# A change to a kernel

A Trainium2 kernel in raw Bass. Each change is traced through the code before it is run; then its result is given, and at the end why.

## The inputs

From the reference program:

~~~python
D_MODEL = 1024
BATCH = 1
SEQ = 256
DEPTH = 2
HEAD_DIM = 64
N_Q_A = 16
N_KV_A = 2
GROUP_A = N_Q_A // N_KV_A
WINDOW = 128
BLOCK = 128
N_H_B = 16
ROT_DIM = HEAD_DIM // 4
ROPE_THETA = 500000.0
D_FF = -(-8 * D_MODEL // (3 * 256)) * 256
N_MIXERS = 2
N_A = (DEPTH + 1) // 2
N_B = DEPTH // 2
QKV_A = (N_Q_A + 2 * N_KV_A) * HEAD_DIM
QKV_B = 3 * N_H_B * HEAD_DIM
EPS = 1e-6
DEPTH_2 = 1
D_MIX = D_MODEL
D_A = D_MIX // 2
D_B = D_MIX - D_A
N_HEADS_A = 8
HEAD_DIM_A = D_A // N_HEADS_A
N_GROUPS_B = 8
GROUP_DIM_B = D_B // N_GROUPS_B
CHUNK = 128
CONV_WIDTH = 31
D_IN = 2 * D_A + 2 * D_B
D_FF_2 = -(-8 * D_MODEL // (3 * 256)) * 256
N_MOD = 6
_drawn_inputs = setup_inputs
def setup_inputs(seed=0):
    out = dict(first_inputs(seed))
    for name, value in second_inputs(seed + 1).items():
        if name != "x":
            out[name + "_2"] = value
    return out
def setup_inputs(seed=0):
    import zlib
    import numpy as np
    out = dict(_drawn_inputs(seed))
    spreads = {}
    factors = {'ada_b': 3.793,
     'norm1_g': 4.121,
     'q_norm_a': 8.0,
     'k_norm_a': 8.0,
     'sinks_a': 6.178,
     'b_in_2': 6.057,
     'a_ln_g_2': 18.811,
     'a_ln_b_2': 43.473,
     'b_conv_b_2': 4.953,
     'b_gn_g_2': 7.866,
     'b_gn_b_2': 40.211,
     'out_norm_a_g_2': 3.547,
     'out_norm_b_g_2': 2.994,
     'a_spatial_b_2': 4.201,
     'norm2_g_2': 4.137,
     'ada_f_b_2': 2.717}
    for name, (base, spread) in spreads.items():
        noise = np.random.default_rng([zlib.crc32(name.encode()), seed]).standard_normal(out[name].shape)
        drawn = base * np.exp(spread * noise) if base else spread * noise
        out[name] = __import__('jax').numpy.asarray(drawn.astype(out[name].dtype))
    for name, factor in factors.items():
        out[name] = (out[name] * factor).astype(out[name].dtype)
    return out
~~~

## The kernel

This version passes the check below. Parts that the changes do not touch are left out, as marked.

~~~python
from contextlib import ExitStack
import numpy as np
import concourse.bass as bass
from concourse import mybir
F32 = mybir.dt.float32
F32R = mybir.dt.float32r
BF16 = mybir.dt.bfloat16
I32 = mybir.dt.int32
ALU = mybir.AluOpType
ACT = mybir.ActivationFunctionType
AX_X = mybir.AxisListType.X
P = 128
D = 1024
T = 256
KT = D // P
HD = 64
# ... lines 17 to 32 left out
def starts(counts):
    at, out = 0, {}
    for name, n in counts:
        out[name] = at
        at += n
    return out
STICK_UNITS = [[9], [10], [11], [12], [], [13], [], [14], [], [15], [], [], [], [], [], []]
U0 = starts(UNITS)
BD = starts(BANKS)
GU_BLOCKS = [(11, range(6)), (24, range(6)), (35, range(5))]
DN_BLOCKS = [17, 30, None]
# ... lines 44 to 49 stand in the diff
QA_GROUPS = [[0], [1, 2, 3, 4], [5, 6, 7, 8]]
QA_ROWS = [8, 0, 1, 2, 3, 4, 5, 6, 7]
# ... lines 52 to 56 left out
COL = starts(ROWS)
# ... lines 58 to 61 left out
def row_pieces():
    out = []
    for name, n in ROWS:
        r = 0
        while r < n:
            at = COL[name] + r
            k = min(n - r, P - at % P)
            out.append((name, r, k, at // P, at % P))
            r += k
# ... lines 71 to 77 stand in the diff
T0 = starts(TEMP)
T_W = sum(n for _, n in TEMP)
C_INVF, C_ROPE, C_KEEP, C_EPS, C_HALFPI, C_ONE = range(6)
def constants():
    k = np.zeros((P, K_W), np.float32)
    t = np.zeros((P, T_W), np.float32)
    tril = np.tril(np.ones((P, P), np.float32))
# ... lines 85 to 87 left out
    rot = np.zeros((P, P), np.float32)
    for base in (0, HD):
# ... lines 90 to 97 left out
    inv = np.power(np.float32(THETA), -np.arange(half, dtype=np.float32) * np.float32(2.0) / np.float32(ROT))
    c = k[:, K0["cols"]:]
    for base in (0, HD):
        c[base:base + half, C_INVF] = inv
        c[base + half:base + ROT, C_INVF] = inv
        c[base:base + ROT, C_ROPE] = 1.0
    c[:, C_KEEP] = 1.0 - c[:, C_ROPE]
# ... lines 105 to 110 stand in the diff
    t[:, T0["mask_a"]:T0["mask_a"] + 3 * P] = np.concatenate([causal, window, causal], 1)
    t[:, T0["mask_b"]:T0["mask_b"] + P] = np.where(i >= j, NEG, 0.0)
    return k, t, tril
def two_pi_parts():
    parts, left = [], 2 * np.pi
    for bits in (6, 15, 24):
        q = np.floor(left * 2.0 ** bits) / 2.0 ** bits
# ... lines 118 to 122 left out
def build(nc, a, out):
    ctx = ExitStack()
    with ctx:
        def sb(name, shape, dt=F32, stack=ctx):
            return stack.enter_context(nc.sbuf_tensor(name, shape, dt))
        def ps(name, shape):
            return ctx.enter_context(nc.psum_tensor(name, shape, F32))
        def sem(name):
            return ctx.enter_context(nc.semaphore(name))
# ... lines 132 to 134 left out
        ADA = sb("ADA", [P, 2, 4, 512])
        ACC = sb("ACC", [P, 2, 512])
        X = sb("X", [P, KT, T])
        XH = sb("XH", [P, KT, T], F32R)
        XL = sb("XL", [P, KT, T], F32R)
        TMP = sb("TMP", [P, KT, T])
        CONST = sb("CONST", [P, K_W])
# ... lines 142 to 147 stand in the diff
        IDB = sb("IDB", [P, P], BF16)
        MASKA = sb("MASKA", [P, 3 * P], BF16)
        MASKB = sb("MASKB", [P, P], BF16)
        s1 = ExitStack()
        with s1:
# ... lines 153 to 163 left out
            QA = sb("QA", [P, 9, T], F32, s1)
# ... lines 165 to 170 left out
            QN = sb("QN", [P, 4, T], F32, s1)
# ... lines 172 to 176 left out
        s2 = ExitStack()
        with s2:
            QB = sb("QB", [P, KT, T], F32, s2)
            KB = sb("KB", [P, KT, T], F32, s2)
            VB = sb("VB", [P, 2, D], F32, s2)
            ZP = sb("ZP", [P, 3, 384], F32, s2)
            AZ = sb("AZ", [P, 3, 384], F32, s2)
            SP = sb("SP", [P, 3, 384], F32, s2)
            AB = sb("AB", [P, 2, 384], F32, s2)
            OH = sb("OH", [P, KT // 2, T], F32R, s2)
            OL = sb("OL", [P, KT // 2, T], F32R, s2)
        s3 = ExitStack()
        with s3:
            WSP = sb("WSP", [P, 8, P], F32, s3)
            TRIL = sb("TRIL", [P, P], F32, s3)
            WT = sb("WT", [P, 8, P], F32, s3)
# ... lines 193 to 212 left out
        EARLY = [ADA[:, :, :, :].rearrange("p h t n -> p (h t) n")] + [
            RAW[:, s0:s0 + 2, :].rearrange("p s (t n) -> p (s t) n", n=512) for s0 in (0, 2)] + [ADA3[:, :, :]]
        M = ps("M", [P, 8, T])
# ... lines 216 to 222 stand in the diff
            return CONST[:, K0[name]:K0[name] + n]
        def cc(i):
            return CONST[:, K0["cols"] + i:K0["cols"] + i + 1]
        def vc(name, i, n=1):
            return VC[:, COL[name] + i:COL[name] + i + n]
        def mod(layer, chunk, i, n=1):
            at = layer * 48 + chunk * 8 + i
            return MOD[:, at:at + n]
        IDENT, ROTM, BLK, ONES, TNEG, ONEG = (kc(n) for n in ("ident", "rot", "blk", "ones", "tneg", "oneg"))
        XTOK = TMP[:, :, :].rearrange("p (m a) t -> p m (a t)", m=2)
        landed = [sem(f"landed{i}") for i in range(4)]
# ... lines 234 to 240 stand in the diff
        silu_ready, midf_ready, midh_ready, mid_ready = (sem(n) for n in ("silu_ready", "midf_ready", "midh_ready", "mid_ready"))
        crows_in, const_in, early_rows_in, late_rows_in, x_in, pos_in, misc_in = (
            sem(n) for n in ("crows_in", "const_in", "early_rows_in", "late_rows_in", "x_in", "pos_in", "misc_in"))
        c_turned, cond_ready, rows_turned, vc_ready, x_turned = (sem(n) for n in ("c_turned", "cond_ready", "rows_turned", "vc_ready", "x_turned"))
        masks_ready, ang_v, ang_s, trig_ready, sink_ready, gain_ready = (
            sem(n) for n in ("masks_ready", "ang_v", "ang_s", "trig_ready", "sink_ready", "gain_ready"))
        qa_sq, qa_gain, qa_ssq, qa_std, qa_rs, qa_spread, qa_n, qa_rot, qa_c, qa_t2, qa_q, ks_t, ks_ready, v_turn, v_turned, va_ready = (
            sem(n) for n in ("qa_sq", "qa_gain", "qa_ssq", "qa_std", "qa_rs", "qa_spread", "qa_n", "qa_rot", "qa_c", "qa_t2", "qa_q", "ks_t", "ks_ready", "v_turn", "v_turned", "va_ready"))
        sa_s, sa_m, sa_mr, sa_nm, sa_d, sa_p, sa_e, sa_t, sa_r, sa_pn, sa_tr, sa_ptc, sa_o = (
            sem(n) for n in ("sa_s", "sa_m", "sa_mr", "sa_nm", "sa_d", "sa_p", "sa_e", "sa_t", "sa_r", "sa_pn", "sa_tr", "sa_ptc", "sa_o"))
        qb_ev, sb_z, sb_zp, sb_az, sb_ex, sb_ln, sb_sp, sb_e, sb_a, sb_o = (
            sem(n) for n in ("qb_ev", "sb_z", "sb_zp", "sb_az", "sb_ex", "sb_ln", "sb_sp", "sb_e", "sb_a", "sb_o"))
        mx_in, mx_tril, mx_wt_t, mx_wt, mx_pad, mx_sg, mx_y0, cv_c, dg_ready, dg_used, cv_ready, ug_ready = (
            sem(n) for n in ("mx_in", "mx_tril", "mx_wt_t", "mx_wt", "mx_pad", "mx_sg", "mx_y0", "cv_c", "dg_ready", "dg_used", "cv_ready", "ug_ready"))
        v_x, v_g, v_mu, v_c, v_s2, v_sd, v_rs, v_n, v_b = (sem(n) for n in ("v_x", "v_g", "v_mu", "v_c", "v_s2", "v_sd", "v_rs", "v_n", "v_b"))
        gn_mu, gn_c, gn_sq, gn_var, gn_std, gn_rs, gn_spread, gn_n, yb_ready = (
            sem(n) for n in ("gn_mu", "gn_c", "gn_sq", "gn_var", "gn_std", "gn_rs", "gn_spread", "gn_n", "yb_ready"))
        sp_done, ya_t, ya_ready = sem("sp_done"), sem("ya_t"), sem("ya_ready")
        on_sq, on_ssq, on_std, on_rs, on_spread, on_t = (sem(n) for n in ("on_sq", "on_ssq", "on_std", "on_rs", "on_spread", "on_t"))
        xo_ready, o_turned, o_copied, o_stored = (sem(n) for n in ("xo_ready", "o_turned", "o_copied", "o_stored"))
# ... lines 261 to 274 left out
        def acc_slot(b):
            return b % 2 if b < len(EARLY) else 0
        def load_rows(engine, tiles, loaded):
            for name, r, n, tile, at in row_pieces():
# ... lines 279 to 281 left out
                if name in ("q_norm_a", "k_norm_a"):
                    for h in range(2):
                        engine.dma_start(VROWS[at:at + 1, tile, HD * h:HD * h + HD], src).then_inc(loaded, 16)
# ... lines 285 to 291 left out
                engine.dma_start(VROWS[at:at + n, tile, :], view[r:r + n, :]).then_inc(loaded, 16)
        block = ctx.enter_context(nc.Block())
        @block.sync
        def _(sp):
# ... lines 296 to 326 left out
            def load_down(layer, base, k, row, i=0):
                rows = [row, row + 1]
# ... lines 329 to 333 left out
            def feed_forward(layer):
# ... lines 335 to 348 left out
                base, b0 = U0[f"dn{layer}"], DN_BLOCKS[layer]
# ... lines 350 to 404 left out
        def _(pool):
            pool.wait_ge(x_in, 16)
            pool.dma_start(CTMP[:, :], a["temp"]).then_inc(misc_in, 16)
            for h in range(2):
                pool.dma_start(SINK[:, h, :], a["sinks_a"][0].partition_broadcast(P)).then_inc(misc_in, 16)
            load_rows(pool, LATE_ROWS, late_rows_in)
            pool.wait_ge(w_used, U0["w_in"])
            pool.dma_start(WSP[:, :, :], a["a_spatial_w_2"][0].rearrange("h t s -> t h s")).then_inc(mx_in, 16)
            pool.dma_start(TRIL[:, :], a["tril"]).then_inc(mx_in, 16)
            for e in range(2):
                pool.dma_start(BSB[HD * e:HD * e + HD, :, :],
                               a["a_spatial_b_2"][0].rearrange("(j e) t -> e j t", e=2)[e].partition_broadcast(HD)).then_inc(mx_in, 16)
            pool.dma_start(LNG[:, :], a["a_ln_g_2"][0].partition_broadcast(P)).then_inc(mx_in, 16)
            pool.dma_start(LNB[:, :], a["a_ln_b_2"][0].partition_broadcast(P)).then_inc(mx_in, 16)
            pool.dma_start(BV[:, :], a["b_in_2"][0, DA:2 * DA].partition_broadcast(P)).then_inc(mx_in, 16)
        @block.scalar
        def _(act):
            act.dma_start(CONST[:, :], a["kept"]).then_inc(const_in, 16)
            act.dma_start(POSI[:, :], a["positions"][0].partition_broadcast(P)).then_inc(pos_in, 16)
            def high(base, k, i=0):
# ... lines 425 to 429 left out
            def wait_tile(stage, group, n, last_unit):
                if n < 2:
                    act.wait_ge(bank_done, BD[stage] + group + 1)
                else:
                    act.wait_ge(w_used, last_unit + 1)
            def norm(n, before=None):
# ... lines 436 to 440 left out
                act.activation(STD[:, :], AUX[:, 0, 0:2], ACT.Sqrt, bias=cc(C_EPS)).then_inc(std_ready, 1)
# ... lines 442 to 450 left out
            def feed_forward(layer):
# ... lines 452 to 456 left out
                def product_highs(i, g):
                    for n in range(2):
                        act.wait_ge(midf_ready, i * 4 + m0 + 2 * g + n + 1)
                        act.activation(MHF[:, bass.ds((i * 4 + 2 * g + n) * T, T)], TMP[:, 4 + 2 * g + n, :], ACT.Copy).then_inc(midh_ready, 1)
# ... lines 461 to 492 left out
            def columns(tiles):
                for r in tiles:
                    n = ROWS_IN_TILE[r]
                    turned = AUX[:, 2 + r // 2, (r % 2) * P:(r % 2) * P + n]
# ... lines 497 to 508 left out
            def qa_take(i):
# ... lines 510 to 519 left out
                rows = QA[:, 8, :] if i == 0 else QN[:, i % 4, :]
# ... lines 521 to 584 left out
            def qb_copy(g):
                if g % 3 < 2:
                    dst, at = (QB, KB)[g % 3], 4 * (g // 3)
# ... lines 588 to 591 left out
                else:
                    for m in range(2):
# ... lines 594 to 597 left out
                        at = 512 * (g // 3)
# ... lines 599 to 675 left out
            act.activation(GSTD[:, :], AUX[:, 5, 0:16], ACT.Sqrt, bias=cc(C_EPS)).then_inc(gn_std, 1)
# ... lines 677 to 719 left out
        def _(dve):
            GAINS = [("norm1_g", 0), ("norm2_g", 0), ("norm1_g", 8), ("norm2_g", 8), ("norm1_g_2", 0),
# ... lines 722 to 726 left out
            def ada_sum(b, second, i=0, rows=range(KT)):
                for kt in rows:
                    w = EARLY[b if b < len(EARLY) else 0][:, kt, :]
                    scale = COND[:, KT * second + kt:KT * second + kt + 1]
                    if b < len(EARLY):
                        if kt % 4 == 0:
                            dve.wait_ge(early_landed[b][kt // 4], 16)
# ... lines 734 to 741 stand in the diff
                        dve.tensor_scalar(acc, w, scale, None, ALU.mult).then_inc(a_chain, 1)
                    else:
# ... lines 744 to 753 stand in the diff
                else:
                    dve.wait_ge(w_used, last_unit + 1)
            def add_tile(layer, chunk, j, mods):
                if j == 0:
                    dve.wait_ge(mod_ready, mods)
                dve.scalar_tensor_tensor(out=X[:, j, :], in0=M[:, j, :], scalar=mod(layer, chunk, j), in1=X[:, j, :],
                                         op0=ALU.mult, op1=ALU.add).then_inc(x_ready, 1)
            def norm(n):
                dve.wait_ge(mod_ready, MODS_BY_NORM[n])
# ... lines 763 to 766 left out
                name, at = GAINS[n]
                dve.scalar_tensor_tensor(out=COEF[:, :], in0=mod(n // 2, 3 * (n % 2) + 1, 0, KT), scalar=1.0,
                                         in1=vc(name, at, KT), op0=ALU.add, op1=ALU.mult).then_inc(coef_ready, 1)
# ... lines 770 to 774 left out
                for j in range(KT + 2):
# ... lines 776 to 778 left out
                    if j >= 2 and n < 6:
                        q = j - 2
                        dve.wait_ge(hh_ready, KT * fill + q + 1)
                        dve.scalar_tensor_tensor(out=XL[:, q, :], in0=TMP[:, q, :], scalar=mod(n // 2, 3 * (n % 2), q),
                                                 in1=XH[:, q, :], op0=ALU.add, op1=ALU.subtract).then_inc(xin_ready, 1)
            def feed_forward(layer, before):
                base, m0 = U0[f"gu{layer}"], FT * layer
                b0, steps = GU_BLOCKS[layer]
# ... lines 787 to 794 left out
                def product_lows(i, g):
                    for n in range(2):
                        m = i * 4 + (2 * g + n)
                        dve.wait_ge(midh_ready, m + m0 + 1)
                        at = bass.ds(m * T, T)
                        dve.tensor_tensor(MLF[:, at], TMP[:, 4 + 2 * g + n, :], MHF[:, at], ALU.subtract).then_inc(mid_ready, 1)
# ... lines 801 to 806 left out
                ada_sum(b0, int(b0 >= 24))
                with dve.Fori(1, 5) as i:
# ... lines 809 to 815 stand in the diff
                    products(i - 1, 1)
                    low(base, 3, i)
                    product_lows(i - 1, 1)
                    ada_sum(b0, second, i, rows=range(4, 8))
# ... lines 820 to 826 stand in the diff
                products(4, 1)
                low(base, 1)
                product_lows(4, 1)
                if 5 in steps:
                    ada_sum(b0 + 5, second)
                products(5, 0)
                product_lows(5, 0)
                b0 = DN_BLOCKS[layer]
                with dve.Fori(0, 2) as i:
# ... lines 836 to 849 stand in the diff
                        dve.wait_ge(bank_done, BD[f"dn{layer}"] + j // 2 + 1)
                    else:
# ... lines 852 to 866 left out
            dve.tensor_scalar(A1, A0, float(1 / (2 * np.pi)), ROUND, ALU.mult, ALU.add).then_inc(ang_v, 1)
            dve.wait_ge(ang_v, 3)
            dve.tensor_scalar(A2, A1, -ROUND, None, ALU.add).then_inc(ang_v, 1)
            for q, part in enumerate(two_pi_parts()):
                dve.wait_ge(ang_v, 4 + q)
                src, dst = (A0, A1) if q % 2 == 0 else (A1, A0)
                dve.scalar_tensor_tensor(out=dst, in0=A2, scalar=-part, in1=src, op0=ALU.mult, op1=ALU.add).then_inc(ang_v, 1)
# ... lines 874 to 886 left out
            dve.tensor_scalar(COS[:, :], COS[:, :], cc(C_ROPE), cc(C_KEEP), ALU.mult, ALU.add).then_inc(trig_ready, 1)
# ... lines 888 to 899 left out
            def qa_rope(i):
# ... lines 901 to 908 left out
                dve.tensor_tensor(QT2[:, i % 2, :], AUX[:, 4, :], SIN[:, :], ALU.mult).then_inc(qa_t2, 1)
            def qa_add(i):
                dve.wait_ge(qa_t2, i + 1)
                dve.tensor_tensor(QA[:, QA_ROWS[i], :], QA[:, QA_ROWS[i], :], QT2[:, i % 2, :], ALU.add).then_inc(qa_q, 1)
# ... lines 913 to 932 left out
            def query_roots(b):
                at = 4 * (b % 4)
                return QRS[:, 1 + b // 4, at:at + 4].rearrange("p (k e) -> p e k", e=2)
            def sa_max(b):
# ... lines 937 to 940 left out
                for blk, lo, hi in ((0, 0, P), (1, P, 3 * P)):
                    dve.reduce_max(SM[:, p, 0, blk:4:2], MB[:, 2 - 2 * p:4 - 2 * p, lo:hi], AX_X).then_inc(sa_m, 1)
# ... lines 943 to 958 left out
                dve.tensor_tensor(small(2), sink, small(1), ALU.add).then_inc(sa_d, 1)
            def sa_divide(b):
# ... lines 961 to 965 left out
                dve.tensor_tensor(SM[:, p, 4, :], RS_SUM[:, p, :], SM[:, p, 3, :], ALU.add).then_inc(sa_t, 1)
# ... lines 967 to 978 left out
            for b in range(8):
# ... lines 980 to 985 left out
                if b % 2 == 0 and b > 0:
                    ada_bias(5 + b // 2)
                half = KT // 2 * (b % 2)
                ada_sum(6 + b // 2, 0, rows=range(half, half + KT // 2))
                attn_low(1, b)
                if b in (1, 3, 5):
                    low(U0["wo_a"], (b + 1) // 2)
            ada_bias(9)
# ... lines 994 to 1000 stand in the diff
            def sb_abs(h):
# ... lines 1002 to 1007 left out
                dve.scalar_tensor_tensor(out=AZ[:, h % 3, :], in0=ZP[:, h % 3, :], scalar=-2.0, in1=z,
                                         op0=ALU.mult, op1=ALU.add).then_inc(sb_az, 1)
            def sb_plus(h):
# ... lines 1011 to 1013 left out
                dve.tensor_tensor(SP[:, h % 3, :], ZP[:, h % 3, :], AZ[:, h % 3, :], ALU.add).then_inc(sb_sp, 1)
            low(base, 0)
            low(base, 1)
            add_down(0)
# ... lines 1018 to 1030 stand in the diff
            sb_plus(0)
            for h in range(16):
                if h + 1 < 16:
# ... lines 1034 to 1041 stand in the diff
                    attn_low(4, (h - 2) // 2)
                if h + 2 < 16:
# ... lines 1044 to 1049 left out
            low(base, 1)
            add_down(1)
# ... lines 1052 to 1058 stand in the diff
            low(base, 4)
            low(base, 5)
            for j in range(4):
                dve.wait_ge(mx_sg, j + 1)
                wait_tile("w_in", 1, j, base + 3)
                dve.scalar_tensor_tensor(out=Y0[:, j, CONV - 1:], in0=M[:, 4 + j, :], scalar=vc("b_in_2", 8 + j), in1=SG[:, j, :],
# ... lines 1065 to 1070 stand in the diff
                return Y0[:, j, at], VC[:, bass.ds(k * 4 + w, 1)]
            def taps(lo, hi):
                with dve.Fori(lo, hi) as k:
                    for j in range(4):
                        src, w = tap(k, j)
                        dve.wait_ge(cv_c, k * 4 + (j - 3 - 4 * PE_TAPS))
                        dve.scalar_tensor_tensor(out=CV[:, j, :], in0=src, scalar=w, in1=CV[:, j, :],
                                                 op0=ALU.mult, op1=ALU.add).then_inc(cv_c, 1)
            dve.wait_ge(mx_pad, 1)
            dve.wait_ge(mx_y0, 4)
            for j in range(4):
                src, w = tap(PE_TAPS, j)
                dve.tensor_scalar(CV[:, j, :], src, w, vc("b_conv_b_2", j), ALU.mult, ALU.add).then_inc(cv_c, 1)
            taps(PE_TAPS + 1, CONV)
            ada_sum(MIX_BLOCK, 1)
            for j in range(4):
                dve.wait_ge(dg_used, 4 * PE_TAPS - 2 + 2 * (j // 2))
                dve.wait_ge(cv_c, 4 * (CONV - PE_TAPS))
                dve.tensor_tensor(CV[:, j, :], CV[:, j, :], AUX[:, j, :], ALU.add).then_inc(cv_ready, 1)
            for j in range(4):
# ... lines 1091 to 1097 stand in the diff
                else:
                    dve.wait_ge(w_used, base + 6)
                dve.tensor_tensor(VX[:, m, :], MB[:, m, :], BV[:, :], ALU.add).then_inc(v_x, 1)
# ... lines 1101 to 1108 left out
            for j in range(4):
                dve.wait_ge(gn_spread, j // 2 + 1)
                dve.tensor_tensor(CV[:, j, :], CV[:, j, :], AUX[:, j, :], ALU.mult).then_inc(gn_n, 1)
# ... lines 1112 to 1118 left out
            for m in range(2):
                dve.wait_ge(v_n, m + 1)
                dve.tensor_tensor(VN[:, m, :], VN[:, m, :], LNB[:, :], ALU.add).then_inc(v_b, 1)
# ... lines 1122 to 1135 left out
            for j in range(4):
                dve.wait_ge(sp_done, j // 2 + 1)
                bias = BSB[:, j, :].unsqueeze(1).to_broadcast([P, 2, P])
                dve.tensor_tensor(TMP[:, j, :].rearrange("p (c t) -> p c t", c=2), AUX[:, j, :].rearrange("p (c t) -> p c t", c=2),
                                  bias, ALU.add).then_inc(ya_t, 1)
# ... lines 1141 to 1156 left out
        def _(pe):
# ... lines 1158 to 1161 left out
            def unit(base, k, i, taus, kts, x_of, first, last, by_rows=None, between=None):
# ... lines 1163 to 1168 left out
                for at, (q, n) in enumerate(pairs):
# ... lines 1170 to 1173 left out
                    cols = slice(q * width + col, q * width + col + P)
# ... lines 1175 to 1185 left out
            def group(base, g, st, i=0, fill=None, middle=None, between=None):
                taus = [(4 * st + n, n * P) for n in range(4)]
                unit(base, 2 * g, i, taus, range(0, 4), operand, True, False, fill)
                if fill is not None:
                    pe.wait_ge(xin_ready, KT * fill + KT)
                if middle is not None:
                    middle()
                unit(base, 2 * g + 1, i, taus, range(4, 8), operand, False, True, between=between)
            def early_means(n):
                return [lambda: mean_square(n, 0), lambda: [mean_square(n, 1), mean_square(n, 2)], lambda: mean_square(n, 3)]
            def values(base, k, kts, col, width, outs, first, last):
# ... lines 1197 to 1199 left out
                for m in range(2):
                    for q, kt in enumerate(kts):
                        rows = slice(m * P, m * P + P)
# ... lines 1203 to 1205 left out
                        pe.matmul(outs[m][0], XH[:, kt, rows], wh, start=start, stop=False, skip_group_check=True)
                        pe.matmul(outs[m][0], XL[:, kt, rows], wh, start=False, stop=False, skip_group_check=True)
                        mm = pe.matmul(outs[m][0], XH[:, kt, rows], wl, start=False, stop=ends, skip_group_check=True)
                    if m == 1:
# ... lines 1210 to 1219 stand in the diff
            def mean_square(n, j):
                pe.wait_ge(sq_ready, KT * n + j + 1)
                mm = token_means(AUX[:, 0, 0:2], TMP[:, j, :], ONES[:, 0:1], j == 0, j == KT - 1)
                if j == KT - 1:
                    mm.then_inc(ssq_ready, 1)
            def norm(n, done=0, blocks=()):
# ... lines 1226 to 1230 left out
                spread(AUX[:, 1, :], RSTD, 0).then_inc(rstd_spread, 1)
# ... lines 1232 to 1237 left out
            def spread(out_ap, columns, at, step=1):
                for m in range(2):
                    col = columns[:, at + step * m:at + step * m + 1]
# ... lines 1241 to 1243 left out
            def feed_forward(layer):
                base, m0 = U0[f"gu{layer}"], FT * layer
                b0, steps = GU_BLOCKS[layer]
# ... lines 1247 to 1257 stand in the diff
                def hidden(kt):
                    return MH[:, kt, :], ML[:, kt, :]
                def hidden_at(i, k):
                    def rows(kt):
                        at = bass.ds((i * 8 + kt) * T, T)
                        return MHF[:, at], MLF[:, at]
                    return rows
                pe.wait_ge(midf_ready, m0 + 20)
# ... lines 1266 to 1282 stand in the diff
            def down_unit(base, k, x_of, order, set0_free, first, ending, i=0, between=None, norm_at=None):
                s = slot(base, k)
                pe.wait_ge(l_ready, base + k + 1 + 4 * i)
                for at, n in enumerate(order):
                    if set0_free is not None and n == 0:
                        pe.wait_ge(midf_ready, set0_free)
                    for q in range(2):
                        xh, xl = x_of(2 * k + q)
                        cols = slice(q * D + n * P, q * D + n * P + P)
# ... lines 1292 to 1300 left out
            pe.transpose(AUX[:, 0, 0:2 * KT], CROWS[:, :], IDENT[0:2 * KT, 0:2 * KT]).then_inc(c_turned, 1)
# ... lines 1302 to 1317 left out
            def qa_mean(i):
# ... lines 1319 to 1324 left out
                at = 4 * (i - first)
                token_means(AUX[:, 2 * (g % 2), at:at + 4], QSQ[:, i % 2, :], BLK[:, 0:P:HD], i == first, True).then_inc(qa_ssq, 1)
# ... lines 1327 to 1331 left out
            def qa_turn(i):
# ... lines 1333 to 1339 left out
                pe.matmul(AUX[:, 4, :], ROTM, QN[:, i % 4, :], start=True, stop=True).then_inc(qa_rot, 1)
            def swap_keys():
                pe.wait_ge(qa_q, 1)
                pe.matmul(AUX[:, 4, :], CTMP[:, T0["swap"]:T0["swap"] + P], QA[:, 8, :], start=True, stop=True).then_inc(ks_t, 1)
            pe.wait_ge(l_ready, base + 1)
            for kt in range(KT):
                pe.wait_ge(xin_ready, kt + 1)
                cols = slice(kt * 256, kt * 256 + P)
                three(M[:, 0, :], WH[:, 0, cols], WL[:, 0, cols], *operand(kt), kt == 0, kt == KT - 1)
                cols = slice(kt * 256 + P, kt * 256 + 2 * P)
# ... lines 1350 to 1362 left out
            unit(base, 2, 0, sets[0], range(4, 8), operand, False, True,
                 between=[spread_key_roots, lambda: qa_turn(0), lambda: None])
# ... lines 1365 to 1368 left out
            unit(base, 3, 0, sets[1], range(0, 4), operand, True, False,
                 between=[lambda: None, lambda: [qa_mean(i) for i in range(1, 5)], lambda: qa_turn(1)])
            ada_reduce(5)
            unit(base, 4, 0, sets[1], range(4, 8), operand, False, True,
                 between=[lambda: qa_turn(2), lambda: qa_turn(3), lambda: qa_turn(4)])
            def sa_scores(b):
                for e in range(2):
                    rows = slice(HD * e, HD * e + HD)
# ... lines 1377 to 1382 left out
            def sa_turn(b):
                for e in range(2):
# ... lines 1385 to 1387 left out
                    for blk in range(3):
                        cols = slice(blk * P, blk * P + P)
                        mm = pe.transpose(AB4[:, e, cols], PR[:, b % 2, e, cols], IDENT)
                    mm.then_inc(sa_tr, 1)
            def sa_rows(b):
# ... lines 1393 to 1395 left out
                for e in range(2):
                    pe.wait_ge(sa_ptc, 2 * b + e + 1)
                    rows = slice(HD * e, HD * e + HD)
# ... lines 1399 to 1411 left out
            for b in range(8):
# ... lines 1413 to 1415 left out
                if b % 2 == 0 and b > 0:
                    ada_reduce(5 + b // 2)
# ... lines 1418 to 1424 stand in the diff
                t, rows = h // 2, slice(HD * (h % 2), HD * (h % 2) + HD)
                if h >= 2:
                    pe.wait_ge(sb_a, h - 1)
                bank = AB4[:, 1 + h % 2, :]
                pe.matmul(bank[:, 0:2 * P], KB[rows, t, 0:P], QB[rows, t, :], start=True, stop=False, skip_group_check=True)
                pe.matmul(bank[:, 2 * P:3 * P], KB[rows, t, P:2 * P], QB[rows, t, P:2 * P], start=False, stop=False, skip_group_check=True)
# ... lines 1431 to 1449 left out
            def tiles_of(k, st, kts, tile, first, last):
# ... lines 1451 to 1453 left out
                for q, kt in enumerate(kts):
                    xh, xl = operand(kt)
                    cols = slice(q * 512 + tile * P, q * 512 + tile * P + P)
# ... lines 1457 to 1462 left out
            def rows_of(k, st, q, first):
# ... lines 1464 to 1468 left out
                for n in range(4):
                    cols = slice(q * 512 + n * P, q * 512 + n * P + P)
# ... lines 1471 to 1474 left out
            def value_rows(k, st, kts, m, half, first, last):
# ... lines 1476 to 1478 left out
                rows = slice(m * P, m * P + P)
# ... lines 1480 to 1490 left out
            def project(c):
                k, at = 6 + c // 4, c % 4
# ... lines 1493 to 1501 left out
                else:
                    value_rows(k, 1, kts, at // 2, at % 2, lower, not lower)
            norm(2, 4)
            group(base, 0, 0, 0, 3)
            group(base, 1, 1)
            pe.wait_ge(qb_ev, 4)
            outs = [(MB[:, m, :], True) for m in range(2)]
            values(base, 4, range(0, 4), 0, 512, outs, True, False)
# ... lines 1510 to 1516 stand in the diff
            project(2)
            c = 3
            for h in range(16):
# ... lines 1520 to 1522 left out
                if h == 9:
# ... lines 1524 to 1531 stand in the diff
                        c += 1
                elif h == 8:
# ... lines 1534 to 1553 left out
            group(base, 0, 0, 0, 6)
            pe.wait_ge(mx_tril, 1)
            for h in range(8):
# ... lines 1557 to 1562 stand in the diff
            def two_taps(i, k0, first, last):
                for q in range(DIAGS):
                    j, k = q % 4, q // 4
                    pe.wait_ge(dg_ready, i * DIAGS + (4 * k0 + q + 1))
                    rows = Y0[:, j, bass.ds(i * 2 + (k0 + k), T)] if not isinstance(i, int) else Y0[:, j, k0 + k:k0 + k + T]
                    pe.matmul(AUX[:, j, :], WSP[:, q, :], rows, start=first and k == 0 and j % 2 == 0, stop=last and k == 1,
# ... lines 1569 to 1576 left out
            for j in range(4):
                pe.wait_ge(cv_ready, 2 + 2 * (j // 2))
# ... lines 1579 to 1585 stand in the diff
                mm = token_means(AUX[:, 5, 4 * j:4 * j + 4], TMP[:, 4 + j, :], BLK[:, 0:P:HD], j == 0, True)
            mm.then_inc(gn_var, 1)
# ... lines 1588 to 1658 left out
~~~

## The check

Each version is built for the chip and then run in the instruction-level simulator with its race detector on. The run must end, and the outputs must be finite and agree with the reference within bounds. A version can fail by a data race, a semaphore race, a deadlock, NaN or inf, wrong values, a read of memory that it has not written, or a refusal by the build. The simulator fills memory that was never written with NaN and refuses most reads of bytes that still belong to an earlier tile.

## Change 1, to the kernel above

~~~diff
--- before.py
+++ after.py
@@ -44,6 +44,8 @@
 QKV_B_BLOCKS = [21, 22, 23]
 QKV_B_COLS = [0, 1024, 2048, 512, 1536, 2560]
 MIX_BLOCK = 34
+FOLDED = 10
+FOLDS = [range(b, min(b + 4, 40)) for b in range(FOLDED, 40, 4)]
 MODS_BY_NORM = [4, 10, 16, 22, 28, 34, 40]
 MODS_BY_OUT = [6, 18, 30]
 MODS_BY_DOWN = [12, 24, 36]
@@ -71,7 +73,7 @@
     return [piece for piece in out if piece[0] != "gap"]
 def row_dmas(tiles):
     return sum(2 if name in ("q_norm_a", "k_norm_a") else 1 for name, _, _, tile, _ in row_pieces() if tile in tiles)
-KEPT = [("ident", P), ("rot", P), ("blk", P), ("ones", P), ("tneg", P), ("oneg", P), ("cols", 8)]
+KEPT = [("ident", P), ("rot", P), ("blk", P), ("ones", P), ("tneg", P), ("oneg", P), ("cols", 8), ("sel", 32)]
 TEMP = [("swap", P), ("mask_a", 3 * P), ("mask_b", P)]
 K0 = starts(KEPT)
 K_W = sum(n for _, n in KEPT)
@@ -105,6 +107,7 @@
     c[:, C_EPS] = EPS
     c[:, C_HALFPI] = np.pi / 2
     c[:, C_ONE] = 1.0
+    k[:, K0["sel"]:K0["sel"] + 32] = i % 32 == np.arange(32)[None, :]
     t[:, T0["swap"]:T0["swap"] + P] = (i == (j + HD) % P)
     causal = np.where(j > i, NEG, 0.0)
     window = np.where(j <= i, NEG, 0.0)
@@ -142,6 +145,7 @@
         VC = sb("VC", [P, N_ROWS])
         MOD = sb("MOD", [P, 160])
         COND = sb("COND", [P, 2 * KT])
+        PART = sb("PART", [P, 16 * (40 - FOLDED)])
         COEF = sb("COEF", [P, KT])
         STD = sb("STD", [P, 2])
         RSTD = sb("RSTD", [P, 2])
@@ -216,7 +220,7 @@
         AUX = ps("AUX", [P, 8, T])
         MB = M[:, :, :].rearrange("p (b h) t -> p b (h t)", h=2)
         AB4 = AUX[:, :, :].rearrange("p (b h) t -> p b (h t)", h=2)
-        ADP = AUX[:, 6, 0:4]
+        ADP = AUX[:, 6, 0:16]
         ON_SUMS = [M[:, 1, 0:2], AUX[:, 5, 32:34]]
         ON_SPREAD = [M[:, 0, :], AUX[:, 4, :]]
         def kc(name, n=P):
@@ -234,7 +238,7 @@
         h_ready, l_ready, w_used, bank_done = sem("h_ready"), sem("l_ready"), sem("w_used"), sem("bank_done")
         a_landed = [sem(f"a_landed{i}") for i in range(2)]
         early_landed = [[sem(f"early_landed{i}_{h}") for h in range(2)] for i in range(len(EARLY))]
-        a_chain, acc_red, mod_ready = sem("a_chain"), sem("acc_red"), sem("mod_ready")
+        a_chain, acc_red, mod_ready, acc_turned, part_ready = (sem(n) for n in ("a_chain", "acc_red", "mod_ready", "acc_turned", "part_ready"))
         x_ready, sq_ready, ssq_ready, std_ready = sem("x_ready"), sem("sq_ready"), sem("ssq_ready"), sem("std_ready")
         rstd_ready, rstd_spread, coef_ready, t_ready = (sem(n) for n in ("rstd_ready", "rstd_spread", "coef_ready", "t_ready"))
         hh_ready, xin_ready = sem("hh_ready"), sem("xin_ready")
@@ -734,8 +738,10 @@
                     elif kt % 4 == 0:
                         dve.wait_ge(a_landed[kt // 4], 16 * (b + 1 - len(EARLY)) + 16 * i)
                     acc = ACC[:, acc_slot(b), :]
-                    if kt == 0 and b >= len(EARLY):
-                        dve.wait_ge(acc_red, b + i)
+                    if kt == 0 and b > FOLDED:
+                        dve.wait_ge(acc_turned, b - FOLDED + i)
+                    elif kt == 0 and b >= len(EARLY):
+                        dve.wait_ge(acc_red, b)
                     elif kt == 0 and b >= 2:
                         dve.wait_ge(acc_red, b - 1)
                     if kt == 0:
@@ -744,10 +750,24 @@
                         dve.wait_ge(a_chain, 8 * b + kt + 8 * i)
                         dve.scalar_tensor_tensor(out=acc, in0=w, scalar=scale, in1=acc,
                                                  op0=ALU.mult, op1=ALU.add).then_inc(a_chain, 1)
-            def ada_bias(b, i=0):
-                dve.wait_ge(acc_red, b + 1 + i)
-                at = bass.ds(i * 4 + 4 * b, 4)
-                dve.tensor_tensor(MOD[:, at], ADP, VC[:, at], ALU.add).then_inc(mod_ready, 1)
+                    if kt == KT - 1 and b >= FOLDED:
+                        ada_part(b, i)
+            def ada_part(b, i):
+                turned = ACC[:, 1, :]
+                dve.wait_ge(a_chain, 8 * b + 8 + 8 * i)
+                dve.transpose(turned, ACC[:, 0, :]).then_inc(acc_turned, 1)
+                dve.wait_ge(acc_turned, b - FOLDED + 1 + i)
+                dve.reduce_sum(PART[:, bass.ds(i * 16 + 16 * (b - FOLDED), 16)], turned.rearrange("p (x r) -> p x r", r=32),
+                               AX_X).then_inc(part_ready, 1)
+            def ada_bias(b):
+                dve.wait_ge(acc_red, b + 1)
+                at = slice(4 * b, 4 * b + 4)
+                dve.tensor_tensor(MOD[:, at], ADP[:, 0:4], VC[:, at], ALU.add).then_inc(mod_ready, 1)
+            def fold_bias(f):
+                b, n = FOLDS[f][0], len(FOLDS[f])
+                dve.wait_ge(acc_red, FOLDED + f + 1)
+                at = slice(4 * b, 4 * b + 4 * n)
+                dve.tensor_tensor(MOD[:, at], ADP[:, 0:4 * n], VC[:, at], ALU.add).then_inc(mod_ready, n)
             def wait_tile(stage, group, n, last_unit):
                 if n < 2:
                     dve.wait_ge(bank_done, BD[stage] + group + 1)
@@ -809,7 +829,6 @@
                     low(base, 0, i)
                     low(base, 1, i)
                     products(i - 1, 0)
-                    ada_bias(b0, i - 1)
                     ada_sum(b0, second, i, rows=range(0, 4))
                     product_lows(i - 1, 0)
                     low(base, 2, i)
@@ -820,7 +839,7 @@
                 low(base, 20)
                 low(base, 21)
                 products(4, 0)
-                ada_bias(b0 + 4)
+                fold_bias(3 * layer)
                 product_lows(4, 0)
                 base = U0[f"dn{layer}"]
                 low(base, 0)
@@ -836,14 +855,13 @@
                     low(base, 2, i)
                     low(base, 3, i)
                     if b0 is not None:
-                        ada_bias(b0 - 1, i * 2)
                         ada_sum(b0, layer, i * 2)
                     low(base, 4, i)
                     low(base, 5, i)
                     if b0 is not None:
-                        ada_bias(b0, i * 2)
                         ada_sum(b0 + 1, layer, i * 2)
                 low(base, 10)
+                fold_bias(3 * layer + 1)
             def add_down(layer):
                 for j in range(KT):
                     if j < KT - 2:
@@ -994,7 +1012,6 @@
             ada_sum(10, 0)
             add_out("wo_a", 0, 0)
             def before_ffn_a():
-                ada_bias(10)
                 add_out("wo_a", 0, 1)
             feed_forward(0, before_ffn_a)
             base = U0["qkv_b"]
@@ -1018,13 +1035,11 @@
             norm(2)
             low(base, 2)
             low(base, 3)
-            ada_bias(20)
             ada_sum(21, 0)
             low(base, 4)
             low(base, 5)
             low(base, 6)
             low(base, 7)
-            ada_bias(21)
             sb_abs(0)
             low(base, 8)
             sb_abs(1)
@@ -1034,8 +1049,8 @@
                     sb_plus(h + 1)
                 for u in STICK_UNITS[h - 1] if h else ():
                     low(base, u)
-                if h in (5, 9):
-                    ada_bias(22 + h // 8)
+                if h == 5:
+                    fold_bias(2)
                 if h < 8:
                     ada_sum(22 + h // 4, 0, rows=range(2 * (h % 4), 2 * (h % 4) + 2))
                 if h % 2 == 0 and h >= 2:
@@ -1052,7 +1067,6 @@
             norm(4)
             low(base, 2)
             low(base, 3)
-            ada_bias(33)
             dve.wait_ge(mx_in, 112)
             dve.tensor_tensor(WSP[:, :, :], WSP[:, :, :], TRIL[:, :].unsqueeze(1).to_broadcast([P, 8, P]), ALU.mult).then_inc(mx_tril, 1)
             dve.memset(Y0[:, :, 0:CONV - 1], 0.0).then_inc(mx_pad, 1)
@@ -1065,6 +1079,7 @@
                                          op0=ALU.add, op1=ALU.mult).then_inc(mx_y0, 1)
             low(base, 6)
             low(base, 7)
+            fold_bias(5)
             def tap(k, j):
                 at = bass.ds(k, T) if not isinstance(k, int) else slice(k, k + T)
                 w = COL["b_conv_w_2"] + j
@@ -1091,7 +1106,6 @@
                 dve.wait_ge(gn_mu, j // 2 + 1)
                 dve.tensor_tensor(CV[:, j, :], CV[:, j, :], AUX[:, j, :], ALU.subtract).then_inc(gn_c, 1)
             low(U0["w_out"], 0)
-            ada_bias(MIX_BLOCK)
             for m in range(2):
                 if m == 0:
                     dve.wait_ge(bank_done, BD["w_in"] + 3)
@@ -1210,10 +1224,19 @@
                         mm.then_inc(w_used, 1)
                     elif last and width == 512:
                         mm.then_inc(bank_done, 1)
-            def ada_reduce(b, i=0):
-                pe.wait_ge(a_chain, 8 * b + 8 + 8 * i)
+            def fold_reduce(f):
+                n = len(FOLDS[f])
+                pe.wait_ge(part_ready, FOLDS[f][-1] + 1 - FOLDED)
+                pe.wait_ge(mod_ready, FOLDS[f][0])
+                at = 16 * (FOLDS[f][0] - FOLDED)
+                parts = PART[:, at:at + 16 * n].rearrange("p (x r) -> p r x", r=4)
+                for r in range(4):
+                    mm = pe.matmul(ADP[32 * r:32 * r + 32, 0:4 * n], kc("sel", 32), parts[:, r, :], start=True, stop=True)
+                mm.then_inc(acc_red, 1)
+            def ada_reduce(b):
+                pe.wait_ge(a_chain, 8 * b + 8)
                 if b > 0:
-                    pe.wait_ge(mod_ready, b + i)
+                    pe.wait_ge(mod_ready, b)
                 for j in range(4):
                     mm = pe.matmul(AUX[:, 6, j:j + 1], ACC[:, acc_slot(b), j * P:(j + 1) * P], cc(C_ONE), start=True, stop=True)
                 mm.then_inc(acc_red, 1)
@@ -1247,11 +1270,11 @@
                 norm(2 * layer + 1, 4)
                 group(base, 0, 0, 0, 3 * layer + 2)
                 group(base, 1, 1)
-                ada_reduce(b0)
                 with pe.Fori(1, 5) as i:
                     for g in range(2):
                         pe.wait_ge(midf_ready, i * 4 + m0 + 2 * g - 2)
-                        group(base, g, g, i, middle=(lambda: ada_reduce(b0, i)) if g == 1 else None)
+                        group(base, g, g, i)
+                fold_reduce(3 * layer)
                 pe.wait_ge(midf_ready, m0 + 18)
                 group(base, 10, 0)
                 base = U0[f"dn{layer}"]
@@ -1266,17 +1289,11 @@
                 pe.wait_ge(mid_ready, m0 + 18)
                 down_unit(base, 0, hidden, [4, 5, 6, 7, 0, 1, 2, 3], m0 + 22, True, False)
                 down_unit(base, 1, hidden, range(8), None, False, False)
-                if 5 in steps:
-                    ada_reduce(b0 + 5)
                 pe.wait_ge(mid_ready, m0 + 22)
-                b0 = DN_BLOCKS[layer]
                 with pe.Fori(0, 2) as i:
                     for k in range(2, 6):
                         down_unit(base, k, hidden_at(i, k), range(8), None, False, False, i)
-                        if k == 3 and b0 is not None:
-                            ada_reduce(b0, i * 2)
-                        if k == 5 and b0 is not None:
-                            ada_reduce(b0 + 1, i * 2)
+                fold_reduce(3 * layer + 1)
                 n = 2 * layer + 2
                 down_unit(base, 10, hidden, range(8), None, False, True,
                           between={4: [0], 5: [1], 6: [2, 3]}, norm_at=n)
@@ -1418,7 +1435,7 @@
                 sa_rows(b)
             ada_reduce(9)
             group(U0["wo_a"], 0, 0, 0, 1)
-            group(U0["wo_a"], 1, 1, middle=lambda: ada_reduce(10), between=early_means(1))
+            group(U0["wo_a"], 1, 1, between=early_means(1))
             feed_forward(0)
             base = U0["qkv_b"]
             def sb_scores(h):
@@ -1510,7 +1527,6 @@
             pe.wait_ge(qb_ev, 8)
             sb_scores(0)
             values(base, 5, range(4, 8), 0, 512, outs, False, True)
-            ada_reduce(21)
             sb_scores(1)
             project(0)
             project(1)
@@ -1524,8 +1540,8 @@
                     pe.wait_ge(qb_ev, 20)
                 if h >= 1:
                     sb_rows(h - 1)
-                if h in (4, 8):
-                    ada_reduce(21 + h // 4)
+                if h == 4:
+                    fold_reduce(2)
                 if h < 8:
                     for _ in range(2 if h < 5 else 1):
                         project(c)
@@ -1557,6 +1573,7 @@
                 mm = pe.transpose(AB4[:, h // 4, (h % 4) * P:(h % 4) * P + P], WSP[:, h, :], IDENT)
             mm.then_inc(mx_wt_t, 1)
             group(base, 1, 1)
+            fold_reduce(5)
             pe.wait_ge(mx_wt, 2)
             pe.wait_ge(mx_pad, 1)
             pe.wait_ge(mx_y0, 4)
@@ -1579,7 +1596,6 @@
                 mm = pe.matmul(AUX[:, j, :], BLK, CV[:, j, :], start=True, stop=True, skip_group_check=True)
                 if j % 2 == 1:
                     mm.then_inc(gn_mu, 1)
-            ada_reduce(MIX_BLOCK)
             values(base, 5, range(4, 8), 0, 512, outs, False, True)
             for j in range(4):
                 pe.wait_ge(gn_sq, j + 1)
~~~

### Trace

1. The diff in order.
   - `FOLDED = 10`; `FOLDS` is 10-13, 14-17, 18-21, 22-25, 26-29, 30-33, 34-37, 38-39.
   - `KEPT` gains `sel`, 32 columns, filled by `i % 32 == arange(32)`.
   - `PART` is new, [128, 480] fp32; `ADP` grows to 16 columns of AUX tile 6.
   - Semaphores `acc_turned` and `part_ready` are new.
   - `ada_sum` has new first-row waits and calls `ada_part`. `ada_bias` loses `i`. `fold_bias` is new.
   - Vector queue: loop and single `ada_bias` calls for blocks 10 and up go; `fold_bias` 0 to 7 come in.
   - Tensor queue: `fold_reduce` is new; `ada_reduce` calls for blocks 10 and up go.

2. Is the folded sum the same number? The vector transpose works on 32×32 blocks, as the Trainium skill's VectorE page states. So `turned[32a+r, 32x+c] = ACC[32a+c, 32x+r]`. `reduce_sum` over the inner 32 leaves `PART[32a+r, x]`, the sum over c of `ACC[32a+c, 32x+r]`, for x in 0..15. Block column 32x+r belongs to MOD column j = x//4 and partition 32(x%4)+r. In `fold_reduce`, `"p (x r) -> p r x", r=4` picks PART column 4X+q with X = 4·blk+j. The matmul with `sel` sums the four a values and writes partitions 32q to 32q+31, column 4·blk+j. That is what `MOD[:, 4b:4b+4n]` expects.

3. Shapes. Stationary [128, 32], moving [128, 4n] with step 4 elements, output [32, 4n], n at most 4. Output starts are 0, 32, 64, 96, all legal column-tile starts. Tile 6 begins bank 3 of AUX (1 KiB per tile), and 16 columns stay inside it. Each start flag clears its own quadrant of that bank, so the four groups do not disturb one another. Matmuls complete in program order, so the single `acc_red` increment on q = 3 covers all four.

4. Is `sel` built properly? `i` is defined in omitted lines. The neighbouring `i == (j + HD) % P` fits either a [128,1] or a [128,128] `i`; only the former broadcasts against [1,32]. The deciding line is left out. `K_W` follows `KEPT`, and `a["kept"]` is filled from `constants()`, so the DMA widths track if the caller uses it.

5. ACC slot 0. `EARLY` has 4 entries, so blocks 4 and up use slot 0. Block 10 waits `acc_red >= 10`, met by `ada_reduce(9)`. Block 11 waits `acc_turned >= 1`. Gate loop i=1 with b=11 waits for 2, and i=4 (block 15) waits for 5. Down loop b=17, i=0 waits for 7; b=18 with offset 2 (block 20) waits for 10. Each count equals the number of earlier transposes from block 10, so overwriting is ordered behind the transpose's read.

6. ACC slot 1 holds `turned`. Could the tensor engine still read an early sum there? Its last such reader is block 3, and block 10's `acc_red >= 10` covers that. Is the transpose to reduce read-after-write guarded? `dve.wait_ge(acc_turned, b - FOLDED + 1 + i)` requires 1 at block 10 and 30 at block 39, exactly this transpose. The next transpose overwriting `turned` waits `a_chain >= 8b+8`, counts from instructions queued behind the previous reduce; VectorE is strict FIFO, so that reduce has finished. The transpose's own input is covered by the same wait.

7. `part_ready` by fold: the waits are 4, 8, 12, 16, 20, 24, 28, 30. Blocks 11 to 16 come in gate 0, 17 to 20 in down 0, 21 before the stick loop, 22 and 23 inside it, 24 to 29 in gate 1, 30 to 33 in down 1, 34 after the taps, 35 to 39 in gate 2. Fold 0 needs block 13, made at i=2; fold 7 needs block 39, made at i=4. PART ranges are disjoint: block 39 writes 464..479, the last of 480 columns.

8. `mod_ready` runs 10, 14, 18, 22, 26, 30, 34, 38, 40. `fold_reduce` waits for `FOLDS[f][0]`, the value after the previous bias, so ADP is not overwritten before its read. Consumers: down 0 wants 12 and gets 14; norm 2 wants 16 and out 1 wants 18, with fold 1 giving 18; norm 3 wants 22 and gets 22 from fold 2; down 1 wants 24, gets 26; norm 4 wants 28 and out 2 wants 30, get 30; norm 5 wants 34 and gets 34; down 2 wants 36, gets 38; norm 6 gets 40. Skipped values still mean all needed columns are written.

9. Can the queues block each other? Fold 0: the tensor queue finishes its loop, runs `fold_reduce(0)`, then group 10. The vector queue waits `acc_red >= 11` after `products(4, 0)`, needing only earlier tensor work. Fold 1: the vector queue issues `low(base, 10)` first, and the tensor queue needs part 8, already made in the first down trip, and mod 14, from `fold_bias(0)`. Fold 2: tensor h=4 against vector h=5, the slots held by the old block-22 pair. Its operand, block 21, was summed before the loop. Fold 5: `fold_reduce(5)` follows group 1 and wants part 24 and mod 30, both from feed forward 1; `fold_bias(5)` follows `mx_y0`. Fold 7 comes before tensor unit 10 and before the final norm. No cycle appears.

10. Removed waits. The tensor queue loses `a_chain` waits, which guarded only its ACC reads, now gone. The vector queue loses `acc_red` waits that guarded ADP reads and ACC reuse, replaced in steps 5 and 8. Whether the weight-load queue leans on `acc_red` is in omitted lines; visible row reads all raise `a_chain`.

11. Bank 3 at the new times: visible stick scores use banks 1 and 2, the mixer turns use banks 0 and 1, taps use tiles 0 to 3, means tiles 0 to 3 and 5. No visible access meets tile 6.

12. `then_inc(mod_ready, n)` adds 4 or 2 from a vector instruction. The skill's constraints list compute semaphores as incrementing by 1, while the language text says they "can". Whether the builder refuses a larger step is not shown. This is the main build risk, with the 2048 extra bytes per partition, whose total cannot be formed.

13. VC reads move later only: block 13 is read after block 15's sum, block 37 after the gate 2 loop. None moves before its load.

14. Weighing: algebra, counts, reuse and ordering all close. The riskiest new access is the overwrite of `turned`, closed by `dve.wait_ge(a_chain, 8 * b + 8 + 8 * i)` on a FIFO engine. What remains is refusal by the build over the increment of 4, the shape of `i` or space, none supported by a printed line. The forecast is a pass.

Verdict before the run: it passes the check (chance of passing: 80 in 100).

### Result

The version passed the check. It also gave the right result on a Trainium2 chip.

## Why change 1 passed

A near version was refused by the build:

~~~text
AssertionError: ran out of SBUF while allocating tensor FOLD (dt.float32[128, 2, 4, 512]); need 16384B, have 4800B (base=224544, top=229344)
  line 1680, in kernel: build(nc, aps, out)
  line 191, in build: FOLD = sb("FOLD", [P, 2, 4, 512], F32, s2)
  line 130, in sb: return stack.enter_context(nc.sbuf_tensor(name, shape, dt))
~~~

From that version to this one (the hunks that bear on the fault; 4 others are left out):

~~~diff
--- before.py
+++ after.py
@@ -74,5 +74,5 @@
 def row_dmas(tiles):
     return sum(2 if name in ("q_norm_a", "k_norm_a") else 1 for name, _, _, tile, _ in row_pieces() if tile in tiles)
-KEPT = [("ident", P), ("rot", P), ("blk", P), ("ones", P), ("tneg", P), ("oneg", P), ("cols", 8), ("sel", 4)]
+KEPT = [("ident", P), ("rot", P), ("blk", P), ("ones", P), ("tneg", P), ("oneg", P), ("cols", 8), ("sel", 32)]
 TEMP = [("swap", P), ("mask_a", 3 * P), ("mask_b", P)]
 K0 = starts(KEPT)
@@ -146,4 +146,5 @@
         MOD = sb("MOD", [P, 160])
         COND = sb("COND", [P, 2 * KT])
+        PART = sb("PART", [P, 16 * (40 - FOLDED)])
         COEF = sb("COEF", [P, KT])
         STD = sb("STD", [P, 2])
@@ -189,5 +190,4 @@
             OH = sb("OH", [P, KT // 2, T], F32R, s2)
             OL = sb("OL", [P, KT // 2, T], F32R, s2)
-            FOLD = sb("FOLD", [P, 2, 4, 512], F32, s2)
         s3 = ExitStack()
         with s3:
@@ -758,5 +740,5 @@
                     acc = ACC[:, acc_slot(b), :]
                     if kt == 0 and b > FOLDED:
-                        dve.wait_ge(fold_in, 64 * (b - FOLDED) + 64 * i)
+                        dve.wait_ge(acc_turned, b - FOLDED + i)
                     elif kt == 0 and b >= len(EARLY):
                         dve.wait_ge(acc_red, b)
@@ -769,4 +751,13 @@
                         dve.scalar_tensor_tensor(out=acc, in0=w, scalar=scale, in1=acc,
                                                  op0=ALU.mult, op1=ALU.add).then_inc(a_chain, 1)
+                    if kt == KT - 1 and b >= FOLDED:
+                        ada_part(b, i)
+            def ada_part(b, i):
+                turned = ACC[:, 1, :]
+                dve.wait_ge(a_chain, 8 * b + 8 + 8 * i)
+                dve.transpose(turned, ACC[:, 0, :]).then_inc(acc_turned, 1)
+                dve.wait_ge(acc_turned, b - FOLDED + 1 + i)
+                dve.reduce_sum(PART[:, bass.ds(i * 16 + 16 * (b - FOLDED), 16)], turned.rearrange("p (x r) -> p x r", r=32),
+                               AX_X).then_inc(part_ready, 1)
             def ada_bias(b):
                 dve.wait_ge(acc_red, b + 1)
@@ -1236,9 +1227,10 @@
             def fold_reduce(f):
                 n = len(FOLDS[f])
-                pe.wait_ge(fold_sum, 2 * f + 2)
+                pe.wait_ge(part_ready, FOLDS[f][-1] + 1 - FOLDED)
                 pe.wait_ge(mod_ready, FOLDS[f][0])
-                for j in range(4):
-                    mm = pe.matmul(ADP[:, j:j + 4 * n - 3:4], FOLD[0:32 * n, f % 2, 0, j * P:(j + 1) * P],
-                                   CONST[0:32 * n, K0["sel"]:K0["sel"] + n], start=True, stop=True)
+                at = 16 * (FOLDS[f][0] - FOLDED)
+                parts = PART[:, at:at + 16 * n].rearrange("p (x r) -> p r x", r=4)
+                for r in range(4):
+                    mm = pe.matmul(ADP[32 * r:32 * r + 32, 0:4 * n], kc("sel", 32), parts[:, r, :], start=True, stop=True)
                 mm.then_inc(acc_red, 1)
             def ada_reduce(b):
~~~

Space was the tightest place. The near version put `FOLD = sb("FOLD", [P, 2, 4, 512], F32, s2)` on top of the `s2` buffers: 2·4·512·4 = 16384 bytes per partition, with 4800 left between 224544 and 229344. The build stopped there, so nothing else in that version was tested.

This version keeps `PART = sb("PART", [P, 16 * (40 - FOLDED)])`, 480 fp32 or 1920 bytes. Widening `sel` from 4 to 32 columns adds 112. With the other sizes unchanged, `s2` ends at about 226576, some 2768 bytes below the top. The deciding rule, that the allocated bytes must fit under that top, comes from the message.

The small buffer is possible because `dve.transpose(turned, ACC[:, 0, :])` and `reduce_sum` cut each block to 16 columns at once, with `turned` placed in the idle ACC slot 1. The VectorE page says that a same-engine read-after-write is unsafe without a wait. `dve.wait_ge(a_chain, 8 * b + 8 + 8 * i)` and `dve.wait_ge(acc_turned, b - FOLDED + 1 + i)` supply the two waits, and `acc_turned` also guards slot 0 against the next block. `fold_reduce` waits for parts 4, 8, 12, 16, 20, 24, 28 and 30, each the last block of its fold.

The trace in hindsight. The forecast was right. Steps 2, 5, 6, 7 and 8 decided it: the transpose algebra, the reuse of both ACC slots, and the `part_ready` and `mod_ready` counts all recount correctly. Space, the risk that the near version's message shows, was left open in step 12 as a total that "cannot be formed", so the pass was not closed there by argument. Step 4 rested on the left-out definition of `i`; steps 10 and 11 spoke only for visible lines. The result settles that the build accepts `then_inc(mod_ready, n)` with n of 4 or 2, that the `sel` assignment builds and gives right values, and that the 2048 added bytes fit. The chip run also gave the right result.

To carry over. When a change keeps partial results for later folding, add the new buffer's bytes per partition to the fullest stack it lives under, then check that each scratch write, its same-engine read and its slot's reuse have a counted wait.
